# A change to a kernel

A Trainium2 kernel in raw Bass. Each change is traced through the code before it is run; then its result is given, and at the end why.

## The inputs

From the reference program:

~~~python
D_MODEL = 1024
BATCH = 1
SEQ = 2048
DEPTH = 1
CTX_LEN = 256
GRID_W = 64
D_MIX = D_MODEL
D_MLSTM = D_MIX // 2
D_HYENA = D_MIX - D_MLSTM
MLSTM_HEADS = 4
MLSTM_HEAD_DIM = D_MLSTM // MLSTM_HEADS
MLSTM_CHUNK = 64
N_GATES = 4 * MLSTM_HEADS
SHORT_CONV = 3
HYENA_ORDER = 2
FILTER_BANDS = 8
FILTER_EMB = 1 + 2 * FILTER_BANDS
FILTER_HIDDEN = 64
DECAY_TARGET = 1e-2
FAST_DECAY_PCT = 0.3
SLOW_DECAY_PCT = 1.5
MIN_DECAY = math.log(DECAY_TARGET) / SLOW_DECAY_PCT
MAX_DECAY = math.log(DECAY_TARGET) / FAST_DECAY_PCT
RMS_EPS = 1e-6
SPLIT_SIZES = [2 * D_MLSTM, D_MLSTM, D_MLSTM, D_MLSTM, N_GATES, (HYENA_ORDER + 1) * D_HYENA, D_HYENA]
D_IN = sum(SPLIT_SIZES)
kernel_name = "hybrid_mlstm_hyena_prefix_dit"
~~~

The reference program's inputs, by name, type and shape:

~~~text
x: float32 [1, 2048, 1024]
c: float32 [1, 1024]
ctx: float32 [1, 256, 1024]
c_ctx: float32 [1024]
w_mod: float32 [1, 1024, 3072]
b_mod: float32 [1, 3072]
pre_gain: float32 [1, 1024]
post_gain: float32 [1, 1024]
w_in: float32 [1, 1024, 4624]
b_gates: float32 [1, 16]
conv_qk_w: float32 [1, 3, 1024]
conv_qk_b: float32 [1, 1024]
mh_gain: float32 [1, 512]
hy_conv_w: float32 [1, 3, 1536]
hy_conv_b: float32 [1, 1536]
filt_w1: float32 [1, 17, 64]
filt_b1: float32 [1, 64]
filt_freq: float32 [1, 2, 64]
filt_w2: float32 [1, 64, 64]
filt_b2: float32 [1, 64]
filt_w3: float32 [1, 64, 1024]
filt_bias: float32 [1, 2, 512]
w_out: float32 [1, 1024, 1024]
~~~

## The kernel

This version passes the check below. Parts that the changes do not touch are left out, as marked.

~~~python
from collections import namedtuple
from contextlib import ExitStack
import math
import numpy as np
import concourse.bass as bass
from concourse import mybir
from concourse.alu_op_type import AluOpType as ALU
ACT = mybir.ActivationFunctionType
AX = mybir.AxisListType
F32 = mybir.dt.float32
F32R = mybir.dt.float32r
P = 128
D = 1024
KD = D // P
T_LAT, T_CTX = 2048, 256
T_ALL = T_CTX + T_LAT
NT_CTX, NT_LAT = T_CTX // P, T_LAT // P
NT = NT_CTX + NT_LAT
ROW = 64
HEADS = 4
# ... lines 21 to 38 left out
def sem_maker(nc, ctx):
    return lambda name: ctx.enter_context(nc.semaphore(name))
def mem_makers(nc, ctx):
    sb = lambda name, shape, dt=F32: ctx.enter_context(nc.sbuf_tensor(name, shape, dt))
    ps = lambda name, shape, dt=F32: ctx.enter_context(nc.psum_tensor(name, shape, dt))
    return sb, ps
def spread(src):
    return src.partition_broadcast(P)
# ... lines 47 to 65 left out
ROOT_D = float(math.sqrt(D))
N_MOD = 8
HC = HEADS * NT
QUARTER = 32
# ... lines 70 to 78 left out
X_AT = 32768
HANDED_BYTES = 81920
class Opening:
    def __init__(self, nc, ctx, base):
        sem = sem_maker(nc, ctx)
        at = lambda name, shape, offset, dt=F32: nc.alloc_sbuf_tensor_at(name, shape, dt, offset=base + offset)
        self.layer = at("layer", [P, 2, HALF_T], 0, F32R)
        self.w3 = at("w3", [P, 2 * P], 8192)
        self.w3_hi = at("w3_hi", [P, 2 * P], 9216, F32R)
        self.w3_lo = at("w3_lo", [P, 2 * P], 10240, F32R)
        self.fb = at("fb", [P, 2, P], 11264)
        self.window = at("window", [P, N2, P], 12288)
        self.xin = at("xin", [P, T_LAT], X_AT)
# ... lines 92 to 105 left out
def project(nc, d, s, svec, ident, hidden, opening):
    with ExitStack() as ctx:
        sb, ps = mem_makers(nc, ctx)
        sem = sem_maker(nc, ctx)
# ... lines 110 to 116 left out
        work = sb("work", [P, 3 * D])
# ... lines 118 to 122 left out
        modrow = [work[:, 2 * D + i * TILE:2 * D + (i + 1) * TILE] for i in range(2)]
        svec_wide = hidden[:, 0:KD * QUARTER].rearrange("p (k m) -> p k m", k=KD)
        quarters = hidden[:, KD * QUARTER:KD * QUARTER + 2]
        second = sb("second", [P, D])
# ... lines 127 to 134 left out
        power = sb("power", [P, 2])
# ... lines 136 to 142 left out
        gate_row, post_row = gate_rows[:, 0:D], gate_rows[:, D:2 * D]
# ... lines 144 to 156 left out
        rows = [work[:, 0:D], work[:, D:2 * D]] + \
            [stage[:, 2, :, :].rearrange("p k n -> p (k n)")[:, i * D:(i + 1) * D] for i in range(2)]
# ... lines 159 to 194 left out
        gate_in = sem("gate_in")
# ... lines 196 to 222 left out
        def _(sp):
            def load_x(j):
                src = d["ctx"][j * P:(j + 1) * P, :] if j < NT_CTX else d["x"][(j - NT_CTX) * P:(j - NT_CTX + 1) * P, :]
                sp.dma_start(rows[row_of(j)], src).then_inc(x_loaded[row_of(j)], 16)
# ... lines 227 to 263 left out
            def load_gate(c):
# ... lines 265 to 268 left out
                sp.dma_start(stage_g, d["w_mod"][N_MOD + c]).then_inc(gate_in, 16)
            def row_transfers(n):
# ... lines 271 to 282 left out
                if n == ENDS_OUT:
                    sp.wait_ge(dve_row, 6)
                    for dr in range(2):
                        end = P - 1 if dr == 0 else 0
                        sp.dma_start(s["small"][dr, 0], bsum[:, dr, end:end + 1]).then_inc(ends_out, 16)
                        sp.dma_start(s["small"][dr, 1], mrow[:, dr, end:end + 1]).then_inc(ends_out, 16)
                if n == CHAIN_IN:
                    sp.wait_ge(ends_out, 64)
                    for dr in range(2):
                        sp.dma_start(chain[:, dr, :, :], s["small"][dr, 0:2].rearrange("w (h c) -> h w c", h=HEADS))\
                          .then_inc(ends_in, 16)
                if n == MPREV_OUT:
                    sp.wait_ge(dve_row, 10)
                    for dr in range(2):
                        sp.dma_start(s["small"][dr, 2].rearrange("(h c) -> h c", h=HEADS), mp[:, dr, :])\
                          .then_inc(mprev_out, 16)
                if n == MPREV_IN:
                    sp.wait_ge(mprev_out, 32)
                    for dr in range(2):
                        sp.dma_start(mprev[:, dr:dr + 1], s["small"][dr, 2]).then_inc(mprev_in, 16)
# ... lines 303 to 306 left out
                if n == ROWS_OUT:
                    sp.wait_ge(dve_row, 13)
                    sp.wait_ge(act_row, 6)
                    for dr in range(2):
                        sp.dma_start(s["rows"][dr], mrow[:, dr, :]).then_inc(rows_out, 16)
                        sp.dma_start(s["small"][dr, 3], wcol[:, dr:dr + 1]).then_inc(rows_out, 16)
                if n == GATE_OUT:
                    sp.wait_ge(gate_row_step, 3)
                    sp.dma_start(s["gate"], gate_row).then_inc(gate_out, 16)
# ... lines 316 to 327 left out
            for n, (t0, width) in enumerate([CTX_T] + LAT_T, G0):
# ... lines 329 to 332 left out
            for i, (t, c0, width) in enumerate(pair_steps(NT)):
# ... lines 334 to 360 left out
            for g in range(2):
                load_after(13 + 2 * g, 1)
                for i, (t, c0, width) in enumerate(pair_steps(NT_LAT)):
                    if i == EDGE:
                        load_after(14 + 2 * g, 0)
                    store(bank_free, n + 1, s["ozh"][g, t, :, c0:c0 + width], n % 4, width)
# ... lines 367 to 385 left out
        def _(pe):
            def turn(j):
# ... lines 388 to 391 left out
                for k in range(KD):
                    mm = pe.transpose(turned_bank(j, k), rows[row_of(j)][:, k * P:(k + 1) * P], ident[:, :])
# ... lines 394 to 402 left out
            for c in range(N_MOD):
                pe.wait_ge(mod_loaded[c], 16)
                for k in range(KD):
                    at = k % 4 * QUARTER
                    mm = pe.matmul(bank[c // 2][at:at + QUARTER, c % 2 * SLOT:(c % 2 + 1) * SLOT], svec_wide[:, k, :],
# ... lines 408 to 450 left out
            for n, (t0, width) in enumerate([CTX_T] + LAT_T, G0):
# ... lines 452 to 462 left out
            def turn_rows():
                pe.wait_ge(act_row, 6)
                for dr in range(2):
                    for w, row in enumerate((arow, wsrow, emrow)):
# ... lines 467 to 470 left out
            for i, (t, c0, width) in enumerate(pair_steps(NT)):
                if i == EDGE:
                    weights(4)
                for c in GATE_SUMS.get(n, ()):
# ... lines 475 to 497 left out
            for g in range(2):
                weights(13 + 2 * g)
                for i, (t, c0, width) in enumerate(pair_steps(NT_LAT)):
# ... lines 501 to 515 left out
        def _(act):
            act.wait_ge(first_in, 32)
            act.activation(svec[:, :, :], cvec[:, :, :], ACT.Silu).then_inc(svec_ready, 1)
            def square(j):
                act.wait_ge(x_loaded[row_of(j)], 16 * rows_before(j))
                act.activation(h_lo[:, :, bass.ts(j, P)], rows[row_of(j)].rearrange("p (k t) -> p k t", k=KD),
                               ACT.Square, accum_out=sumsq[:, j:j + 1]).then_inc(ssq_ready, 1)
            def modulate(j):
                stream = int(j < NT_CTX)
# ... lines 525 to 602 left out
            for n, (t0, width) in enumerate([CTX_T] + LAT_T, G0):
# ... lines 604 to 623 left out
            for i, (t, c0, width) in enumerate(pair_steps(NT)):
# ... lines 625 to 654 left out
            for g, func in enumerate((ACT.Sigmoid, ACT.Silu)):
                split(14 + 2 * g, 0, g + 8, n)
                for i, (t, c0, width) in enumerate(pair_steps(NT_LAT)):
# ... lines 658 to 678 left out
        def _(pool):
            def root(j):
                pool.wait_ge(ssq_ready, j + 1)
                pool.tensor_tensor(rstd[:, j:j + 1], sumsq[:, j:j + 1], power[:, 1:2], ALU.add)\
                    .then_inc(eps_added, 1)
                pool.wait_ge(eps_added, j + 1)
                pool.tensor_tensor(rstd[:, j:j + 1], rstd[:, j:j + 1], power[:, 0:1], ALU.pow)\
# ... lines 686 to 691 left out
            pool.memset(power[:, 0:1], -0.5).then_inc(power_set, 1)
            pool.memset(power[:, 1:2], D * EPS).then_inc(power_set, 1)
# ... lines 694 to 706 left out
        def _(dve):
            def normalise(j):
                dve.wait_ge(rstd_ready, j + 1)
                dve.tensor_scalar(rows[row_of(j)], rows[row_of(j)], rstd[:, j:j + 1], None, ALU.mult)\
# ... lines 711 to 746 left out
            def modulate(j):
                stream = int(j < NT_CTX)
# ... lines 749 to 764 left out
            def taps(n, slot, c, r, width, blk, rows):
                dve.wait_ge(raw_ready, c + 1)
                dve.wait_ge(bank_free, n + 1)
                u = raw[r][:, 0:width].rearrange("p (a b) -> p a b", a=rows)
                y = res[slot][:, 0:width].rearrange("p (a b) -> p a b", a=rows)
                e = width // rows
# ... lines 771 to 799 left out
            def accumulate_gate(c):
                dve.wait_ge(gate_in, 16 * (c + 1))
# ... lines 802 to 907 left out
                                                    fcol[:, 2 * layer + 1:2 * layer + 2], ALU.add, ALU.mult)
                        if step == 1:
                            ins = dve.tensor_scalar(k, a, 1.0 / (2 * math.pi), MAGIC, ALU.mult, ALU.add)
                        elif step == 2:
                            ins = dve.tensor_scalar(k, k, -MAGIC, None, ALU.add)
                        elif step in (3, 4):
                            ins = dve.scalar_tensor_tensor(a, k, -(TWO_PI_A, TWO_PI_B)[step - 3], a, ALU.mult, ALU.add)
                        elif step == 5:
                            ins = dve.tensor_scalar(a, a, PI_DOWN, -PI_DOWN, ALU.min, ALU.max)
                        ins.then_inc(hid_step[j], 1)
            for i, done in enumerate((O0, O0 + NT_LAT, O0 + A_TILES, O0 + A_TILES + NT_LAT, Z0)):
                split(14 + i, i % 2, done)
                if i % 4 == 0:
                    reduced(i // 4)
            dve.wait_ge(opening.layer_hi, 2)
            layer, w3_hi = opening.layer, opening.w3_hi
            for e in range(2):
                high, low = (slice(h * HALF_P, (h + 1) * HALF_P) for h in (e, 1 - e))
                dve.tensor_tensor(layer[low, e, :], hidden[high, :], layer[high, e, :].bitcast(F32), ALU.subtract)\
                   .then_inc(opening.layer_lo, 1)
            dve.wait_ge(opening.w3_high, 1)
            dve.tensor_tensor(opening.w3_lo[:, :], opening.w3[:, :], w3_hi[:, :].bitcast(F32), ALU.subtract)\
               .then_inc(opening.w3_low, 1)
# ... lines 931 to 937 stand in the diff
        at = lambda name, shape, offset: nc.alloc_sbuf_tensor_at(name, shape, F32, offset=base + offset)
        self.kq = at("kq", [P, SLOTS, HEADS, P], 0)
        self.v1 = at("v1", [P, SLOTS, HEADS, V1], 8192)
        self.cols = at("cols", [P, 2, 3, HC], 16448)
        self.mpb = at("mpb", [P, 2, HC], 18176)
# ... lines 943 to 953 stand in the diff
    def load_kv(self, sp, s, c):
        slot = c % SLOTS
        sp.dma_start(self.kq[:, slot], s["k"][c]).then_inc(self.kv_in[slot], 16)
        sp.dma_start(self.v1[:, slot, :, 0:DH], s["v"][c].rearrange("p (h v) -> p h v", h=HEADS))\
          .then_inc(self.kv_in[slot], 16)
    def load(self, sp, d, s):
        self.load_kv(sp, s, 0)
        sp.dma_start(self.cols[:, :, :, :].rearrange("p d w r -> p (d w r)"), s["cols"]).then_inc(self.cols_in, 16)
        for dr in range(2):
            sp.dma_start(self.wc[:, dr, :], spread(s["small"][dr, 3])).then_inc(self.wc_in, 16)
        self.load_kv(sp, s, 1)
        sp.dma_start(self.gain[:, :], d["gaincol"]).then_inc(self.wo_in, 16)
        for half in range(2):
            cut = slice(half * HEADS, (half + 1) * HEADS)
# ... lines 968 to 976 stand in the diff
        sem = sem_maker(nc, ctx)
        y_hi = sb("y_hi", [P, KD, P], F32R)
        sb("early_m", [P, LAYER_BYTES // 4])
        yh = sb("yh", [P, 2, HEADS, P])
# ... lines 981 to 998 stand in the diff
        CB = sb("CB", [P, NT_LAT + 1, HEADS, V1])
        late = nc.alloc_sbuf_tensor_at("late", [P, 6 * D], F32, offset=early.raw_offset)
        y_lo = nc.alloc_sbuf_tensor_at("y_lo", [P, KD, P], F32R, offset=early.raw_offset + 4 * 6 * D)
        wib = nc.alloc_sbuf_tensor_at("wib", [P, 2, HEADS, P], F32, offset=early.raw_offset + 4 * 7 * D)
        x = late[:, 0:2 * D].rearrange("p (b n) -> p b n", b=2)
        E = late[:, 2 * D:3 * D].rearrange("p (d h t) -> p d h t", d=2, h=HEADS)
# ... lines 1005 to 1010 stand in the diff
        h = kw[:, 0, 0]
        yb = kw[:, 0, 1]
        squared_heads = kw[:, 1, 0]
        squared_out = [kw[:, 1, c].rearrange("p h t -> p (h t)") for c in range(2)]
        psS = ps("psS", [P, HEADS, P])
        psY = ps("psY", [P, HEADS, P])
        psK = [psS, psY]
        psN = ps("psN", [P, 4, TILE])[:, :, 0:2 * V1].rearrange("p (d a) (b v) -> p d a b v", d=2, b=2)
# ... lines 1019 to 1025 stand in the diff
        wo_low_h = sem("wo_low_h")
        kv_in = early.kv_in
        k_turned = sem("k_turned")
        kwf_ready = sem("kwf_ready")
        kwb_ready = sem("kwb_ready")
        uf_ready = sem("uf_ready")
        ub_ready = sem("ub_ready")
        cf_ready = sem("cf_ready")
        ub_taken = sem("ub_taken")
        cb_ready = sem("cb_ready")
        step_in = [sem(f"step_in{i}") for i in range(2)]
        fin_in = [sem(f"fin_in{i}") for i in range(2)]
# ... lines 1038 to 1044 stand in the diff
        q_scaled = sem("q_scaled")
        s_ready = sem("s_ready")
        p_ready = sem("p_ready")
        num_ready = sem("num_ready")
        den_step = sem("den_step")
        h_step = sem("h_step")
        h_ready = sem("h_ready")
        gated = sem("gated")
        zz_ready = sem("zz_ready")
        ssq_ready = sem("ssq_ready_m")
        guard_added = sem("guard_added")
        rinv_ready = sem("rinv_ready")
        y_ready = sem("y_ready")
        y_turned = sem("y_turned")
        ym_hi = sem("ym_hi")
        ym_lo = sem("ym_lo")
        yh_hi = sem("yh_hi")
        yh_lo = sem("yh_lo")
        hy_summed = sem("hy_summed")
        acc_ready = sem("acc_ready")
        squared = sem("squared_o")
        z_ready = sem("z_ready")
        root_step = sem("root_step")
        res_ready = sem("res_ready")
        block = ctx.enter_context(nc.Block())
        def column(dr, which, c, hd):
            return cols[:, dr, which, c + hd * NT:c + hd * NT + 1]
        def decay(dr, c, hd):
            return wc[:, dr, c + hd * NT:c + hd * NT + 1]
        def backward_done(c):
            return c + 1 if c < 2 else c
        def lat(n):
            return LAST - n
        def kv_slot(n):
            return (n + 1) % 2
        def steps_in(n):
            return (48 if n % 2 else 16) + 80 * (n // 2)
        def scaled_q(n):
            return z[:, 1].rearrange("p (d h t) -> p d h t", d=2, h=HEADS) if n == 1 else wib
        @block.sync
        def _(sp):
            def load_kv(c):
                sp.wait_ge(uf_ready, c - SLOTS + 1)
                sp.wait_ge(ub_ready, backward_done(c - SLOTS))
                early.load_kv(sp, s, c)
# ... lines 1090 to 1098 stand in the diff
                sp.wait_ge(ub_ready, backward_done(c))
                sp.dma_start(qT[:, kv_slot(n)], s["q"][lat(n)]).then_inc(step_in[n % 2], 16)
# ... lines 1101 to 1115 stand in the diff
                b = n % 2
                if n >= 2:
                    sp.wait_ge(yh_lo, n - 1)
                sp.dma_start(yh[:, b], s["y"][lat(n)]).then_inc(yh_in[b], 16)
            def load_x(n):
                b = n % 2
                if n < 2:
                    sp.wait_ge(wo_low_m, HEADS)
                sp.dma_start(x[:, b], d["x"][bass.ts(lat(n), P), :]).then_inc(x_in[b], 16)
            def store(n):
                b = n % 2
                sp.wait_ge(res_ready, n + 1)
# ... lines 1128 to 1147 stand in the diff
                if 0 < n < LAST:
                    load_step(n + 1)
                    load_fin(n + 1)
                    load_yh(n + 1)
                if n >= 2:
                    store(n - 2)
                if n < NT_LAT:
                    load_x(n)
            for b in range(2):
                sp.wait_ge(out_done[b], 16 * (NT_LAT // 2))
        @block.gpsimd
        def _(pool):
            pool.memset(v1[:, :, :, DH:V1], 1.0).then_inc(const_set, 1)
            pool.memset(power[:, 0, :], -0.5).then_inc(const_set, 1)
            pool.memset(power[:, 1, :], DH * EPS).then_inc(const_set, 1)
# ... lines 1163 to 1169 stand in the diff
                    pool.wait_ge(p_ready, n)
                else:
# ... lines 1172 to 1179 stand in the diff
            def scale_q(n, dr):
                pool.wait_ge(wi_ready, 2 * n + dr + 1)
                if n == 0:
                    pool.wait_ge(step_in[0], steps_in(0))
                w = scaled_q(n)[:, dr]
# ... lines 1185 to 1191 stand in the diff
                pool.tensor_tensor(zg[:, b], og[:, b], zg[:, b], ALU.mult).then_inc(zz_ready, 1)
            def head_root(n):
                b = n % 2
                pool.wait_ge(ssq_ready, n + 1)
                pool.tensor_tensor(rinv[:, b, :], ssq[:, b, :], power[:, 1, :], ALU.add).then_inc(guard_added, 1)
                pool.wait_ge(guard_added, n + 1)
                pool.tensor_tensor(rinv[:, b, :], rinv[:, b, :], power[:, 0, :], ALU.pow).then_inc(rinv_ready, 1)
            def out_root(n):
                b = n % 2
                if n >= 2:
                    pool.wait_ge(res_ready, n - 1)
                pool.wait_ge(squared, 2 * n + 2)
                pool.tensor_tensor(root[:, b:b + 1], sumsq[:, b, 0:1], sumsq[:, b, 1:2], ALU.add).then_inc(root_step, 1)
                pool.wait_ge(root_step, 3 * n + 1)
                pool.tensor_tensor(root[:, b:b + 1], root[:, b:b + 1], power_o[:, 1:2], ALU.add).then_inc(root_step, 1)
# ... lines 1207 to 1213 stand in the diff
                low_wo(k)
            cover(0)
            for dr in range(2):
                scale_q(0, dr)
            cover(1)
            for dr in range(2):
                scale_q(1, dr)
            for n in range(1, NT_LAT + 2):
                if 1 < n < NT_LAT:
                    scale_q(n, 0)
                if 0 < n <= NT_LAT:
                    gates(n - 1)
                if 1 < n < NT_LAT:
                    scale_q(n, 1)
                if 0 < n <= NT_LAT:
                    head_root(n - 1)
                if n + 1 < NT_LAT:
                    cover(n + 1)
                if n >= 2:
                    out_root(n - 2)
        @block.tensor
        def _(pe):
            def turn_k(c):
                pe.wait_ge(kv_in[c % SLOTS], 32 * (c // SLOTS) + 32)
# ... lines 1238 to 1268 left out
            def scores(n):
                slot = kv_slot(n)
                pe.wait_ge(step_in[n % 2], steps_in(n))
# ... lines 1272 to 1316 left out
            def turn_y(n):
                pe.wait_ge(y_ready, n + 1)
# ... lines 1319 to 1337 left out
        def _(act):
            act.wait_ge(early.cols_in, 16)
            def weigh_forward(c):
                act.wait_ge(k_turned, c + 1)
                if c >= 2:
                    act.wait_ge(uf_ready, c - 1)
                for hd in range(HEADS):
                    ins = act.activation(kw[:, c % 2, 0, hd, :], psK[c % 2][:, hd, :], ACT.Copy,
                                         scale=column(0, 1, c, hd))
                ins.then_inc(kwf_ready, 1)
            def take_backward(c):
                slot = {0: NT_LAT - 1, 1: NT_LAT}.get(c, c - 3)
                act.wait_ge(ub_ready, backward_done(c))
                act.copy(CB[:, slot].rearrange("p (a b) v -> p a b v", a=2), psN[:, 1]).then_inc(ub_taken, 1)
            def scale_gain():
                act.wait_ge(early.wo_in, 48)
                act.activation(gains[:, :], gain[:, :], ACT.Copy, scale=float(math.sqrt(DH))).then_inc(gains_ready, 1)
            def high_wo(k):
                act.wait_ge(early.wo_in, 48)
                if k < HEADS:
                    if k == 0:
                        act.wait_ge(early.y_out, 16 * GROUPS)
                    act.wait_ge(gains_ready, 1)
                    act.activation(w_hi[:, k, :], raw[:, k, :], ACT.Copy, scale=gains[:, k:k + 1])\
                       .then_inc(wo_high, 1)
                else:
                    act.copy(w_hi[:, k, :], raw[:, k, :]).then_inc(wo_high, 1)
            def inter(n, dr):
# ... lines 1366 to 1377 stand in the diff
                    ins = act.activation(scaled_q(n)[:, dr, hd, :], mb[:, b, dr, hd, :], ACT.Exp, scale=-1.0, bias=m)
                ins.then_inc(wi_ready, 1)
            def weights(n, dr):
                act.wait_ge(masked, 2 * n + dr + 1)
                for hd in range(HEADS):
                    ins = act.activation(E[:, dr, hd, :], E[:, dr, hd, :], ACT.Exp, scale=-1.0,
                                         bias=column(dr, 0, lat(n) + NT_CTX, hd))
                ins.then_inc(e_ready, 1)
            def squares(n):
                b = n % 2
                act.wait_ge(gated, n + 1)
                for hd in range(HEADS):
                    ins = act.activation(squared_heads[:, hd, :], og[:, b, hd, :], ACT.Square, accum_out=ssq[:, b, hd:hd + 1])
                ins.then_inc(ssq_ready, 1)
            def out_squares(n):
                b = n % 2
                act.wait_ge(acc_ready, n + 1)
                if n >= 2:
                    act.wait_ge(root_step, 3 * n - 3)
                act.wait_ge(ssq_ready, min(n + 2, NT_LAT))
                for c in range(2):
                    act.activation(squared_out[c], acc[:, c, :], ACT.Square, accum_out=sumsq[:, b, c:c + 1]).then_inc(squared, 1)
            def high_hyena(n):
                act.wait_ge(yh_in[n % 2], 16 * (n // 2) + 16)
                if n:
                    act.wait_ge(hy_summed, n)
                act.copy(y_hi[:, HEADS:KD, :], yh[:, n % 2]).then_inc(yh_hi, 1)
            def high_mlstm(n):
                act.wait_ge(y_turned, n + 1)
                if n:
                    act.wait_ge(acc_ready, n)
                act.copy(y_hi[:, 0:HEADS, :], psY[:, :, :]).then_inc(ym_hi, 1)
            for c in range(NT):
                if c < NT - 1:
                    weigh_forward(c)
                if c >= 1 and c - 1 != 2:
                    take_backward(c - 1)
# ... lines 1415 to 1421 stand in the diff
                    inter(0, c - (NT - 2))
            take_backward(NT - 1)
            high_hyena(0)
            for dr in range(2):
                inter(1, dr)
            for n in range(NT_LAT + 2):
                if 1 < n < NT_LAT:
                    for dr in range(2):
                        inter(n, dr)
                if 0 < n <= NT_LAT:
                    squares(n - 1)
                if 1 < n <= NT_LAT:
                    high_hyena(n - 1)
                if n + 1 < NT_LAT:
# ... lines 1436 to 1444 stand in the diff
            dve.wait_ge(early.cols_in, 16)
            def weigh_backward(c):
                if c < NT - 1:
                    dve.wait_ge(kwf_ready, c + 1)
                else:
                    dve.wait_ge(k_turned, c + 1)
                if c >= 2:
                    dve.wait_ge(ub_ready, backward_done(c - 2))
                w = cols[:, 1, 1, :].rearrange("p (h c) -> p h c", h=HEADS)[:, :, c:c + 1]
                dve.tensor_tensor(kw[:, c % 2, 1], psK[c % 2][:, :, :], w.to_broadcast([P, HEADS, P]), ALU.mult)\
                   .then_inc(kwb_ready, 1)
            def forward(c):
                dve.wait_ge(uf_ready, c + 1)
                if c == 0:
                    dve.tensor_copy(CF[:, 1].rearrange("p (a b) v -> p a b v", a=2), psN[:, 0]).then_inc(cf_ready, 1)
                    return
                dve.wait_ge(cf_ready, c)
                old = CF[:, 1] if c == 1 else CF[:, c - 2]
                for hd in range(HEADS):
                    ins = dve.scalar_tensor_tensor(CF[:, c - 1, hd, :], old[:, hd, :], decay(0, c, hd),
# ... lines 1465 to 1481 stand in the diff
                    dve.wait_ge(ub_taken, 2)
                else:
                    dve.wait_ge(ub_taken, NT - 1)
                    dve.wait_ge(cb_ready, done - 1)
                for hd in range(HEADS):
# ... lines 1487 to 1493 stand in the diff
                if n:
                    dve.wait_ge(gated, n)
                floor = cols[:, :, 2, :].rearrange("p d (h c) -> p d h c", h=HEADS)[:, :, :, c]
                floor = floor.rearrange("p d (a b) -> p d a b", a=2)
                size = psN[:, :, :, :, DH]
                dn = den[:, :, :].rearrange("p d (a b) -> p d a b", a=2)
                dve.scalar_tensor_tensor(dn, size, -1.0, floor, ALU.mult, ALU.max).then_inc(den_step, 1)
                dve.wait_ge(den_step, 3 * n + 1)
                dve.tensor_tensor(dn, size, dn, ALU.max).then_inc(den_step, 1)
                dve.wait_ge(den_step, 3 * n + 2)
                dve.reciprocal(den[:, :, :], den[:, :, :]).then_inc(den_step, 1)
                dve.wait_ge(den_step, 3 * n + 3)
                dve.tensor_tensor(h.rearrange("p (a b) v -> p a b v", a=2), psN[:, 0, :, :, 0:DH],
                                  dn[:, 0].unsqueeze(3).to_broadcast([P, 2, 2, DH]), ALU.mult).then_inc(h_step, 1)
                dve.wait_ge(h_step, n + 1)
                for hd in range(HEADS):
                    ins = dve.scalar_tensor_tensor(h[:, hd, :], psN[:, 1, hd // 2, hd % 2, 0:DH],
                                                   den[:, 1, hd:hd + 1], h[:, hd, :], ALU.mult, ALU.add)
                ins.then_inc(h_ready, 1)
            def products(n):
                dve.wait_ge(s_ready, n + 1)
                dve.wait_ge(e_ready, 2 * n + 2)
                if n:
                    dve.wait_ge(num_ready, n)
                for dr in range(2):
                    ins = dve.tensor_tensor(pm[:, dr], psS[:, :, :], E[:, dr], ALU.mult)
                ins.then_inc(p_ready, 1)
            def low_mlstm(n):
                dve.wait_ge(ym_hi, n + 1)
                dve.tensor_tensor(y_lo[:, 0:HEADS, :], psY[:, :, :], y_hi[:, 0:HEADS, :].bitcast(F32), ALU.subtract)\
                   .then_inc(ym_lo, 1)
            def low_hyena(n):
                dve.wait_ge(yh_hi, n + 1)
                if n == 0:
                    dve.wait_ge(wo_low_h, HEADS)
                dve.tensor_tensor(y_lo[:, HEADS:KD, :], yh[:, n % 2], y_hi[:, HEADS:KD, :].bitcast(F32), ALU.subtract)\
                   .then_inc(yh_lo, 1)
            def outputs(n):
                b = n % 2
                dve.wait_ge(rinv_ready, n + 1)
                dve.wait_ge(zz_ready, n + 1)
                if n:
                    dve.wait_ge(y_turned, n)
                dve.tensor_tensor(yb, zg[:, b], rinv[:, b, :].unsqueeze(2).to_broadcast([P, HEADS, DH]), ALU.mult)\
                   .then_inc(y_ready, 1)
            def gate_out(n):
                b = n % 2
# ... lines 1541 to 1547 stand in the diff
                    dve.tensor_tensor(z[:, b, cut], acc[:, c, :], gate[:, cut], ALU.mult).then_inc(z_ready, 1)
            def residual(n):
                b = n % 2
                dve.wait_ge(root_step, 3 * n + 3)
                dve.wait_ge(z_ready, 2 * n + 2)
                dve.wait_ge(x_in[b], 16 * (n // 2) + 16)
                dve.scalar_tensor_tensor(z[:, b], z[:, b], root[:, b:b + 1], x[:, b], ALU.mult, ALU.add)\
                   .then_inc(res_ready, 1)
            for n in range(NT_LAT + 2):
                if 0 < n <= NT_LAT:
                    heads_out(n - 1)
                if n >= 2:
                    low_mlstm(n - 2)
                if n < NT_LAT:
                    products(n)
                if n == 0:
                    low_hyena(0)
                if 1 < n <= NT_LAT:
                    low_hyena(n - 1)
                if n < LAST:
                    backward(lat(n) + NT_CTX, lat(n))
                if 0 < n <= NT_LAT:
                    outputs(n - 1)
                if n >= 2:
# ... lines 1572 to 1577 left out
F_TILES = N2 // 4
ROW_TILES = NQ // 4
W_TILES = N2 // 2
HALF_P = P // 2
# ... lines 1582 to 1607 left out
def back_tiles(o):
    rows, back = [(o, "back_rows", t) for t in range(ROW_TILES)], [(o, "back", t) for t in range(F_TILES)]
    return rows[0:4] + back[0:1] + rows[4:5] + back[1:2] + rows[5:6] + back[2:4]
# ... lines 1611 to 1632 left out
    tiles = in_time_tiles("P") + signal_tiles("P", "turn") + [("P", "norm", 0)] + signal_tiles(0, "x_outer")
    tiles += filter_outer_tiles("P") + [("P", "norm", 1)] + filter_rows_tiles("P") + inner_pairs("P", None)
# ... lines 1635 to 1652 left out
def placed(tiles, start, earlier):
    places, free, counts = {}, dict(earlier), {"act": 0, "dve": 0}
    for i, tile in enumerate(tiles):
        e, bank = taker(tile), bank_at(start + i)
        counts[e] += 1
        places[tile] = Place(i + 1, bank, e, counts[e], free.get(bank))
# ... lines 1659 to 1661 left out
IN_GROUP, LEFT_BY_GROUP = placed(GROUP, 0, LEFT)
IN_TAIL, _ = placed(TAIL, 0, LEFT)
assert LEFT == LEFT_BY_GROUP
def hyena(nc, d, s, ident, hidden, opening, early):
    with ExitStack() as ctx:
        sb, ps = mem_makers(nc, ctx)
        sem = sem_maker(nc, ctx)
# ... lines 1669 to 1679 left out
        assert nc.sbuf_base == early.raw_offset
# ... lines 1681 to 1684 left out
        assert nc.sbuf_base == early.raw_offset + HANDED_BYTES - X_AT
        x2 = sb("x2", [P, T_LAT])
# ... lines 1687 to 1722 left out
        y_out = early.y_out
        block = ctx.enter_context(nc.Block())
        def in_opening(g, tile):
            return tile[0] == "P" or g == 0
# ... lines 1727 to 1736 left out
        def wait_taken(engine, g, tile, groups_ago=0):
            at = IN_GROUP[tile] if groups_ago else place(g, tile)
            e = at.taken_by
            if in_opening(g, tile):
                engine.wait_ge(taken[e], at.count)
            else:
                wait_count(engine, taken[e], g, TAKEN[e], FIRST[e] + at.count - groups_ago * TAKEN[e])
# ... lines 1744 to 1746 left out
        def wait_bank(g, tile):
            at = place(g, tile)
            if at.before:
                e, n = at.before
# ... lines 1751 to 1754 left out
            return at.bank
        @block.sync
        def _(sp):
# ... lines 1758 to 1781 left out
            def body(g, ahead):
# ... lines 1783 to 1796 left out
                else:
                    early.load(sp, d, s)
# ... lines 1799 to 1826 left out
        def _(pe):
# ... lines 1828 to 1860 left out
            def inner_tile(g, u, stage, rows, src, t):
                wait_taken(pe, g, (u, rows, t))
# ... lines 1863 to 1891 left out
            def back_tile(g, o, t):
                wait_taken(pe, g, (o, "back_rows", (6 * t + 5) // 4))
                dst = bank[wait_bank(g, (o, "back", t))]
                for half in range(2):
                    for b in (0, 2, 1):
                        at = 2 * P * half + HALF_P * b
                        mm = pe.matmul(dst[:, at:at + P], Ai[:, 6 * t + 3 * half + b, :], back[:, b, :],
# ... lines 1899 to 1909 left out
                turn_tile(0, "P", xin, t)
# ... lines 1911 to 1922 left out
                outer_tile(0, ("P", "f_outer", t), f[:, 0], t)
# ... lines 1924 to 1927 left out
                inner_tile(0, "P", "f_inner", "f_rows", A2f, t)
# ... lines 1929 to 2080 left out
        def _(dve):
# ... lines 2082 to 2097 left out
            def weigh(g, u, loads):
                wait_count(dve, group_in, g, 32, 32 * loads)
                for t in range(W_TILES):
                    src = by_order[wait_filled(dve, g, (u, "in_time", t))]
                    at = slice(2 * t, 2 * t + 2)
                    dve.tensor_tensor(f[:, :, at, :].rearrange("p o n c -> p n o c"), src,
                                      window[:, at, :].unsqueeze(2).to_broadcast([P, 2, 2, P]),
# ... lines 2105 to 2138 left out
            def products(g, o, t):
# ... lines 2140 to 2142 left out
                src, at = by_four[wait_filled(dve, g, (o, "x_inner", t))], slice(4 * t, 4 * t + 4)
                re, im = slice(0, HALF_P), slice(HALF_P, P)
                dve.tensor_tensor(prod[:, at, :], src, H[:, 0, at, :], ALU.mult)
                dve.tensor_tensor(crossed[im, t % 2], src[re], H[re, 1, at, :], ALU.mult)
                dve.scalar_tensor_tensor(crossed[re, t % 2], src[im], -1.0, H[im, 1, at, :], ALU.mult, ALU.mult)\
# ... lines 2148 to 2197 left out
def build(nc, d, out, stages=("project", "hyena", "output")):
    scratch = {
        "gates": (P, T_ALL), "k": (NT, P, HEADS, P), "q": (NT_LAT, P, HEADS, P), "v": (NT, P, CH),
        "hy": (3 * GROUPS, P, T_LAT),
        "ozh": (2, NT_LAT, P, CH), "zh": (GROUPS, P, T_LAT), "rows": (2, HEADS * NT, P), "small": (2, 4, HEADS * NT),
        "gate": (1, D), "cols": (P, 6 * HC),
# ... lines 2204 to 2206 left out
    with ExitStack() as ctx:
        svec = ctx.enter_context(nc.sbuf_tensor("svec", [P, KD, 2], F32))
        ident = ctx.enter_context(nc.sbuf_tensor("ident", [P, P], F32))
        with nc.sbuf_tensor("hidden", [P, HALF_T], F32) as hidden:
            handed = nc.sbuf_base
            opening, early = Opening(nc, ctx, handed), Early(nc, ctx, handed)
            project(nc, d, s, svec, ident, hidden, opening)
            if "hyena" in stages:
                hyena(nc, d, s, ident, hidden, opening, early)
        if "output" in stages:
            mixer(nc, d, s, out, ident, early)
# ... lines 2218 to 2267 left out
def lay_out(a):
# ... lines 2269 to 2277 left out
    for kind in range(4):
        at = slice(32 * kind, 32 * kind + HEADS)
        w_gate[:, :, at] = g[:, kind * HEADS:(kind + 1) * HEADS].reshape(KD, P, HEADS).transpose(1, 0, 2)
        gbias[at, 0] = a["b_gates"][0, kind * HEADS:(kind + 1) * HEADS]
    wm = a["w_mod"][0].reshape(KD, P, 3 * D // SLOT, SLOT).transpose(2, 1, 0, 3)
# ... lines 2283 to 2290 left out
    before = row[:, None] <= row[None, :]
    far = np.float32(1e30)
    out = {
        "x": a["x"][0], "ctx": a["ctx"][0],
        "cvec": np.stack([columns(a["c"][0]), columns(a["c_ctx"])], 2),
        "w_mod": wm, "bmod": columns(a["b_mod"][0, :2 * D]), "bgate": a["b_mod"][0, 2 * D:][None],
# ... lines 2297 to 2299 left out
        "mask": np.stack([np.where(before, 0, far), np.where(before.T, 0, far)], 1).astype(np.float32),
# ... lines 2301 to 2307 left out
        "w_out": a["w_out"][0].reshape(KD, P, D).transpose(1, 0, 2),
    }
    return {k: np.ascontiguousarray(v) for k, v in out.items()}
def kernel(**inputs):
# ... lines 2312 to 2317 left out
    out = nc.dram_tensor("out", (T_LAT, D), F32, kind="ExternalOutput").ap()
    build(nc, d, out)
    r = run_bass_kernel_spmd(nc, [arrays], core_ids=[0])
    return r.results[0]["out"].reshape(1, T_LAT, D)
~~~

## The check

Each version is built for the chip and then run in the instruction-level simulator with its race detector on. The run must end, and the outputs must be finite and agree with the reference within bounds. A version can fail by a data race, a semaphore race, a deadlock, NaN or inf, wrong values, a read of memory that it has not written, or a refusal by the build. The simulator fills memory that was never written with NaN and refuses most reads of bytes that still belong to an earlier tile. The race detector takes semaphore waits and drains, with what follows from them, as order. Queue order serves between TensorE's matmuls and transposes, except in the row-tile case below; on another engine it does not order a compute instruction's write after an earlier compute instruction's read, whatever the distance. It also counts as data races, when nothing orders them, two engines on one PSUM bank and 32-partition quadrant, reads included; two matmuls from different row tiles of one tiling mode into one bank and quadrant; and two Pool instructions in which different Q7 cores both read or both write the same 16 partitions, the cores being counted from each operand's start partition. A wait on an engine's compute instruction covers its earlier compute instructions. Most reads of SBUF or PSUM bytes last written under another tensor's name are refused, padding included.

## Change 1, to the kernel above

~~~diff
--- before.py
+++ after.py
@@ -931,7 +931,13 @@
 V1 = DH + 1
 LAST = NT_LAT - 1
 SLOTS = 4
-HIGH_WO = (2, 3, 4, 5, 6, 7, 8, 9)
+HIGH_WO = {2: 4, 3: 5, 4: 6, 5: 7, 6: 1, 7: 2, 8: 3, 9: 0}
+WO_NTH = {k: i + 1 for i, k in enumerate(HIGH_WO.values())}
+STEPS_IN = 160
+BACKWARD_AT = 13
+def rows_of(s, dr, t):
+    src = s["rows"][dr].rearrange("(h c) t -> c h t", h=HEADS)
+    return spread(src[t + NT_CTX:t + NT_CTX + 1].rearrange("c h t -> (c h) t"))
 class Early:
     def __init__(self, nc, ctx, base):
         sem = sem_maker(nc, ctx)
@@ -943,11 +949,18 @@
         self.wc = at("wc", [P, 2, HC], 18752)
         self.mask = at("mask", [P, 2, P], 19328)
         self.gain = at("gain", [P, HEADS], 20352)
+        self.gains = at("gains", [P, HEADS], 20448)
+        self.power = at("power_m", [P, 2, HEADS], 20384)
+        self.power_o = at("power_o", [P, 2], 20416)
         self.raw_offset = base + X_AT
         self.raw = at("wo_raw", [P, KD, D], X_AT)
+        self.og = at("og", [P, 2, HEADS, P], X_AT + 32768)
+        self.zg = at("zg", [P, 2, HEADS, P], X_AT + 36864)
+        self.gate = at("gate", [P, D], X_AT + 40960)
+        self.mb = at("mb", [P, 2, 2, HEADS, P], X_AT + 45056)
         self.kv_in = [sem(f"kv_in{i}") for i in range(SLOTS)]
         self.wc_in = sem("wc_in")
-        self.mpb_in = sem("mpb_in")
+        self.steps_in = sem("first_steps_in")
         self.cols_in = sem("cols_in")
         self.wo_in = sem("wo_in")
         self.y_out = sem("y_out_h")
@@ -968,9 +981,15 @@
             sp.dma_start(self.raw[:, cut], d["w_out"][:, cut]).then_inc(self.wo_in, 16)
         self.load_kv(sp, s, 2)
         self.load_kv(sp, s, 3)
-        sp.dma_start(self.mask[:, :, :], d["mask"]).then_inc(self.mpb_in, 16)
+        sp.dma_start(self.mask[:, :, :], d["mask"]).then_inc(self.steps_in, 16)
         for dr in range(2):
-            sp.dma_start(self.mpb[:, dr, :], spread(s["small"][dr, 2])).then_inc(self.mpb_in, 16)
+            sp.dma_start(self.mpb[:, dr, :], spread(s["small"][dr, 2])).then_inc(self.steps_in, 16)
+        for dr in range(2):
+            sp.dma_start(self.mb[:, 0, dr], rows_of(s, dr, LAST)).then_inc(self.steps_in, 16)
+        for b in range(2):
+            sp.dma_start(self.og[:, b].rearrange("p h v -> p (h v)"), s["ozh"][0, LAST - b]).then_inc(self.steps_in, 16)
+            sp.dma_start(self.zg[:, b].rearrange("p h v -> p (h v)"), s["ozh"][1, LAST - b]).then_inc(self.steps_in, 16)
+        sp.dma_start(self.gate[:, :], spread(s["gate"][0])).then_inc(self.steps_in, 16)
 def mixer(nc, d, s, out, ident, early):
     with ExitStack() as ctx:
         sb, ps = mem_makers(nc, ctx)
@@ -981,18 +1000,13 @@
         kw = sb("kw", [P, 2, 2, HEADS, P])
         assert nc.sbuf_base == early.raw_offset
         sb("raw_m", [P, KD * D])
-        og = sb("og", [P, 2, HEADS, P])
-        zg = sb("zg", [P, 2, HEADS, P])
-        gate = sb("gate", [P, D])
-        gains = sb("gains", [P, HEADS])
+        sb("steps_m", [P, 3 * D])
+        sb("mb_m", [P, 2 * D])
         den = sb("den", [P, 2, HEADS])
         ssq = sb("ssq", [P, 2, HEADS])
         rinv = sb("rinv", [P, 2, HEADS])
         sumsq = sb("sumsq_o", [P, 2, 2])
         root = sb("root_o", [P, 2])
-        power = sb("power_m", [P, 2, HEADS])
-        power_o = sb("power_o", [P, 2])
-        mb = sb("mb", [P, 2, 2, HEADS, P])
         w_hi = sb("wo_hi", [P, KD, D], F32R)
         w_lo = sb("wo_lo", [P, KD, D], F32R)
         CF = sb("CF", [P, NT_LAT, HEADS, V1])
@@ -1005,6 +1019,8 @@
         pm = late[:, 3 * D:4 * D].rearrange("p (d h t) -> p d h t", d=2, h=HEADS)
         z = late[:, 4 * D:6 * D].rearrange("p (b n) -> p b n", b=2)
         raw, mask, gain = early.raw, early.mask, early.gain
+        og, zg, gate, mb = early.og, early.zg, early.gate, early.mb
+        gains, power, power_o = early.gains, early.power, early.power_o
         cols, mpb, wc = early.cols, early.mpb, early.wc
         kq, v1 = early.kq, early.v1
         kT, qT = kq[:, 0:2], kq[:, 2:4]
@@ -1019,7 +1035,6 @@
         acc = ps("acc", [P, 2, TILE])
         grown = [psN[:, 0], acc[:, :, 0:2 * V1].rearrange("p a (b v) -> p a b v", b=2)]
         const_set = sem("const_set")
-        gate_in = sem("gate_in_m")
         gains_ready = sem("gains_ready")
         wo_high = sem("wo_high")
         wo_low_m = sem("wo_low_m")
@@ -1038,7 +1053,6 @@
         yh_in = [sem(f"yh_in{i}") for i in range(2)]
         x_in = [sem(f"xo_in{i}") for i in range(2)]
         out_done = [sem(f"out_done{i}") for i in range(2)]
-        first_rows_in = sem("first_rows_in")
         masked = sem("masked")
         e_ready = sem("e_ready")
         wi_ready = sem("wi_ready")
@@ -1090,9 +1104,7 @@
             def load_rows(n):
                 b, t = n % 2, lat(n)
                 for dr in range(2):
-                    src = s["rows"][dr].rearrange("(h c) t -> c h t", h=HEADS)
-                    sp.dma_start(mb[:, b, dr], spread(src[t + NT_CTX:t + NT_CTX + 1].rearrange("c h t -> (c h) t")))\
-                      .then_inc(step_in[b] if n else first_rows_in, 16)
+                    sp.dma_start(mb[:, b, dr], rows_of(s, dr, t)).then_inc(step_in[b], 16)
             def load_first_q(n):
                 c = NT - 3 - n
                 sp.wait_ge(uf_ready, c + 1)
@@ -1101,15 +1113,14 @@
             def load_step(n):
                 b, t, slot = n % 2, lat(n), kv_slot(n)
                 sp.wait_ge(num_ready, n - 1)
+                load_rows(n)
                 sp.dma_start(kT[:, slot], s["k"][t + NT_CTX]).then_inc(step_in[b], 16)
                 sp.dma_start(qT[:, slot], s["q"][t]).then_inc(step_in[b], 16)
                 sp.dma_start(v1[:, slot, :, 0:DH], s["v"][t + NT_CTX].rearrange("p (h v) -> p h v", h=HEADS))\
                   .then_inc(step_in[b], 16)
-                load_rows(n)
             def load_fin(n):
                 b, t = n % 2, lat(n)
-                if n >= 2:
-                    sp.wait_ge(y_ready, n - 1)
+                sp.wait_ge(y_ready, n - 1)
                 sp.dma_start(og[:, b].rearrange("p h v -> p (h v)"), s["ozh"][0, t]).then_inc(fin_in[b], 16)
                 sp.dma_start(zg[:, b].rearrange("p h v -> p (h v)"), s["ozh"][1, t]).then_inc(fin_in[b], 16)
             def load_yh(n):
@@ -1128,20 +1139,13 @@
                 sp.dma_start(out[bass.ts(lat(n), P), :], z[:, b]).then_inc(out_done[b], 16)
             for c in range(SLOTS, NT):
                 load_kv(c)
-                if c == 5:
+                if c == 7:
                     sp.wait_ge(early.y_out, 16 * GROUPS)
                     load_yh(0)
-                    load_rows(0)
-                if c == 7:
+                if c == 9:
                     load_rows(1)
-                if c == 9:
-                    load_fin(0)
-                if c == 11:
-                    sp.dma_start(gate[:, :], spread(s["gate"][0])).then_inc(gate_in, 16)
                 if c == 13:
                     load_yh(1)
-                if c == 15:
-                    load_fin(1)
             load_first_q(1)
             load_first_q(0)
             for n in range(NT_LAT + 2):
@@ -1163,7 +1167,7 @@
             pool.memset(power_o[:, 0:1], -0.5).then_inc(const_set, 1)
             pool.memset(power_o[:, 1:2], D * EPS).then_inc(const_set, 1)
             pool.wait_ge(const_set, 5)
-            pool.wait_ge(early.mpb_in, 48)
+            pool.wait_ge(early.steps_in, STEPS_IN)
             def cover(n):
                 b = n % 2
                 if n:
@@ -1172,8 +1176,6 @@
                     pool.wait_ge(wo_low_m, HEADS)
                 if n:
                     pool.wait_ge(step_in[b], steps_in(n))
-                else:
-                    pool.wait_ge(first_rows_in, 32)
                 for dr in range(2):
                     pool.tensor_tensor(E[:, dr], mb[:, b, dr],
                                        mask[:, dr:dr + 1, :].to_broadcast([P, HEADS, P]), ALU.add).then_inc(masked, 1)
@@ -1185,7 +1187,8 @@
                 pool.tensor_tensor(w, w, qT[:, kv_slot(n)], ALU.mult).then_inc(q_scaled, 1)
             def gates(n):
                 b = n % 2
-                pool.wait_ge(fin_in[b], 32 * (n // 2) + 32)
+                if n >= 2:
+                    pool.wait_ge(fin_in[b], 32 * (n // 2))
                 pool.wait_ge(h_ready, n + 1)
                 pool.tensor_tensor(og[:, b], h, og[:, b], ALU.mult).then_inc(gated, 1)
                 pool.wait_ge(gated, n + 1)
@@ -1207,7 +1210,7 @@
                 pool.wait_ge(root_step, 3 * n + 2)
                 pool.tensor_tensor(root[:, b:b + 1], root[:, b:b + 1], power_o[:, 0:1], ALU.pow).then_inc(root_step, 1)
             def low_wo(k):
-                pool.wait_ge(wo_high, k + 1)
+                pool.wait_ge(wo_high, WO_NTH[k])
                 pool.tensor_tensor(w_lo[:, k, :], raw[:, k, :], w_hi[:, k, :].bitcast(F32), ALU.subtract)\
                     .then_inc(wo_low_h, 1)
             for k in range(HEADS, KD):
@@ -1366,12 +1369,10 @@
                 b = n % 2
                 if n:
                     act.wait_ge(step_in[b], steps_in(n))
-                else:
-                    act.wait_ge(first_rows_in, 32)
                 if n > 1:
                     act.wait_ge(num_ready, n)
                 else:
-                    act.wait_ge(early.mpb_in, 48)
+                    act.wait_ge(early.steps_in, STEPS_IN)
                     act.wait_ge(wo_low_h, HEADS)
                 for hd in range(HEADS):
                     m = mpb[:, dr, lat(n) + NT_CTX + hd * NT:lat(n) + NT_CTX + hd * NT + 1]
@@ -1415,7 +1416,7 @@
                 if c == 1:
                     scale_gain()
                 if c in HIGH_WO:
-                    high_wo(HIGH_WO.index(c))
+                    high_wo(HIGH_WO[c])
                 if c in (NT - 4, NT - 3):
                     weights(0, c - (NT - 4))
                 if c in (NT - 2, NT - 1):
@@ -1436,9 +1437,11 @@
                     weights(n + 1, 0)
                 if n >= 2:
                     out_squares(n - 2)
+                if n == 1:
+                    high_mlstm(0)
                 if n + 1 < NT_LAT:
                     weights(n + 1, 1)
-                if 0 < n <= NT_LAT:
+                if 1 < n <= NT_LAT:
                     high_mlstm(n - 1)
         @block.vector
         def _(dve):
@@ -1465,17 +1468,9 @@
                                                    grown[c % 2][:, hd // 2, hd % 2, :], ALU.mult, ALU.add)
                 ins.then_inc(cf_ready, 1)
             def low_wo(k):
-                dve.wait_ge(wo_high, k + 1)
+                dve.wait_ge(wo_high, WO_NTH[k])
                 dve.scalar_tensor_tensor(w_lo[:, k, :], raw[:, k, :], gains[:, k:k + 1],
                                          w_hi[:, k, :].bitcast(F32), ALU.mult, ALU.subtract).then_inc(wo_low_m, 1)
-            dve.wait_ge(early.wc_in, 32)
-            for c in range(NT):
-                if c != 2:
-                    weigh_backward(c)
-                if c:
-                    forward(c - 1)
-                if c - 1 in HIGH_WO[:HEADS]:
-                    low_wo(HIGH_WO.index(c - 1))
             def backward(c, slot):
                 done = {0: 1}.get(c, NT_LAT + 3 - c)
                 if c == 0:
@@ -1487,7 +1482,16 @@
                     ins = dve.scalar_tensor_tensor(CB[:, slot - 1, hd, :], CB[:, slot, hd, :], decay(1, c, hd),
                                                    CB[:, slot - 1, hd, :], ALU.mult, ALU.add)
                 ins.then_inc(cb_ready, 1)
-            backward(0, NT_LAT)
+            dve.wait_ge(early.wc_in, 32)
+            for c in range(NT):
+                if c != 2:
+                    weigh_backward(c)
+                if c:
+                    forward(c - 1)
+                if HIGH_WO.get(c - 1, KD) < HEADS:
+                    low_wo(HIGH_WO[c - 1])
+                if c == BACKWARD_AT:
+                    backward(0, NT_LAT)
             def heads_out(n):
                 c = lat(n) + NT_CTX
                 dve.wait_ge(num_ready, n + 1)
@@ -1541,7 +1545,7 @@
                 if n >= 2:
                     dve.wait_ge(out_done[b], 16 * (n // 2))
                 if n == 0:
-                    dve.wait_ge(gate_in, 16)
+                    dve.wait_ge(early.steps_in, STEPS_IN)
                 for c in range(2):
                     cut = slice(c * TILE, (c + 1) * TILE)
                     dve.wait_ge(squared, 2 * n + c + 1)
~~~

### Trace

1. Hunks in order.
   - HIGH_WO becomes a dict {2:4, 3:5, 4:6, 5:7, 6:1, 7:2, 8:3, 9:0}. WO_NTH, STEPS_IN=160, BACKWARD_AT=13 and `rows_of` are new.
   - Early gains `gains`, `power`, `power_o`, `og`, `zg`, `gate` and `mb` at fixed offsets. `mpb_in` becomes `steps_in`.
   - `load` adds DMAs into `mb[:,0]`, `og`, `zg` and `gate`.
   - mixer replaces its own allocations by `steps_m` and `mb_m`, aliases the Early tensors, and drops `gate_in` and `first_rows_in`.
   - SP: `load_rows` moves first in `load_step`, `load_fin` always waits, and the loads at c=5..15 are rearranged.
   - Pool, ACT and DVE waits move to `early.steps_in`. `gates` waits on `fin_in` only from n=2. `low_wo` waits WO_NTH.
   - `high_mlstm(0)` moves before `weights(2,1)`. `backward(0)` moves to c=13.

2. Bytes. `gain` ends at 20368, `power` is 20384..20416, `power_o` 20416..20424, `gains` 20448..20464: disjoint. The `raw_offset` assertion puts `early_m`+`yh`(4096)+`kw`(8192) in 32768 bytes, so `early_m` covers 20480. From X_AT: `og` 32768..36864, `zg` ..40960, `gate` ..45056, `mb` ..53248. `steps_m` is 12288 bytes (32768..45056) and `mb_m` is 8192 (45056..53248). The reservations match, and the total shrinks slightly.

3. Does `mb` leave the handed range? HANDED_BYTES-X_AT=49152, and `x2` starts there in hyena. `mb[:,0]` is 45056..49152 and ends exactly at that line. `mb[:,1]` overlaps the first 4096 bytes of `x2`. The early load writes only `self.mb[:, 0, dr]`. `mb[:,1]` is first written by `load_rows(1)` at c=9, in mixer, after SP's `wait_ge(early.y_out, 16 * GROUPS)` at c=7. An outstanding hyena store out of `x2` is covered.

4. What else lies on `x2` in mixer? `den`, `ssq`, `rinv`, `sumsq` and `root` start at 53248, and `w_hi[:,0]` spans roughly 53408..57504 against `x2`'s end 57344. `w_hi[:,0]` is written by `high_wo(0)`, now last, still under its `y_out` wait. `w_hi[:,4]` goes first at c=2 with no such wait: does it hit a store source? It and slices 1..3 lie past `x2`. Which tensor the y stores read is in left-out lines. `gains` and `power`, written early in mixer, lie below `x2`. `den` waits for `num_ready`, which follows the masks, hence `wo_low_m` 4, `wo_high` 8 and `y_out`. The printed lines show no conflict.

5. Early loads in hyena: are 32768..49152 past X_AT idle in the last group? `early.load` sits in the `else:` of `body`. The waits before it and the tensors at those bytes are left out, so this stays open. The DRAM sources `rows`, `ozh` and `gate` come from project, whose final waits are left out too. k and v from the same stage were already loaded at this place.

6. `steps_in` count: mask 16, mpb 32, mb 32, og+zg 64, gate 16, together 160. Every waiter uses 160, the full sum, so no partial completion can satisfy it; the Trainium skill's DMA page warns that only the full count means landed.

7. `step_in`: parity 1 gets rows 32 plus first q 16 = 48 for n=1. Parity 0 gets q 16 for n=0. Each `load_step` adds 32+48=80: n=2 needs 96, n=3 needs 128, n=15 needs 48+560=608, all matching `steps_in(n)`. Moving `load_rows` up keeps it behind `num_ready, n - 1`. For n=2 that means step 0's numerator is done, after `q_scaled` and `p_ready`, which follow `inter(0)` and `cover(0)` reading `mb[:,0]`.

8. `fin_in`: loads now begin at n=2. `gates(2)` waits 32 on parity 0, `gates(3)` 32 on parity 1, `gates(15)` 32*7=224, the seventh load of that parity. n=0 and 1 rely on Pool's 160 wait. `load_fin(2)` waits `y_ready` 1; that follows rinv, so ACT's squares of `og[:,0]` and DVE's read of `zg[:,0]` are finished. The last case, `load_fin(15)`, waits `y_ready` 14, step 13, same parity. DVE's gate read has its own 160 wait.

9. WO order: ACT increments for 4,5,6,7,1,2,3,0, so WO_NTH is 1..8 in that order. Pool k=4..7 waits 1..4. DVE acts at c=7..10: `HIGH_WO.get(6)`=1 waits 5, then 2 waits 6, 3 waits 7, 0 waits 8. Were gains written when DVE reads them? `high_wo(1)` waits `gains_ready`, and `wo_high` 5 follows it.

10. Reuse of `raw`: `E` lies on raw[:,2] and waits `wo_low_m` 4, all four DVE reads. `z` (4,5), `y_lo` (6) and `wib` (7) need Pool's reads; `inter` and `low_hyena` wait `wo_low_h` 4. x (0,1) waits `wo_low_m` 4, so k=0 coming last does no harm. `pm` (3) is written by DVE after its own low parts and the mask chain.

11. Deadlock at c=9/10? ACT at c=9 takes `weigh_forward(9)`, `take_backward(8)`, then `high_wo(0)` on `y_out`, stores already issued in hyena. DVE at c=10 waits `wo_high` 8 after `weigh_backward(10)`, whose `kwf_ready` 11 comes from ACT at c=10, already past `high_wo(0)`. No cycle. ACT's `weights(0,0)` at c=14 needs `cover(0)`, which needs c=10's low part.

12. `backward(0)` at c=13 waits `ub_taken` 2. `take_backward` 0 and 1 fill slots 15 and 16 and give counts 1 and 2; later takes fill 0..14. `cb_ready` 1 is still the first increment, and the `def` now precedes the loop.

13. `high_mlstm(0)` before `weights(2,1)`: could `y_turned` 1 need `e_ready` 6? It needs `outputs(0)` on DVE, behind `products(1)` (e_ready 4, given at n=0) and `backward`. `head_root(0)` and `gates(0)` need `h_ready` 1 and squares(0), issued earlier on ACT. `weights(2,0)` needs `cover(2)`, behind `products(1)` and `load_step(2)`. `products(2)` already stood behind `low_mlstm(0)`, so PE's turn cannot need step 2's numerator. The later loop runs 1..15 once each.

14. Values: `rows_of(s, dr, LAST)` indexes 17, the former t+NT_CTX. `ozh` indices 15 and 14 equal lat(0) and lat(1). Both PE and Pool operands stay in SBUF with unchanged shapes.

15. Weighing: no printed line shows a fault. The riskiest access is the early load into 32768..49152 past X_AT during hyena's last group. What closes it on the printed side is that `mb[:, 0]` alone is loaded and the assert at HANDED_BYTES bounds it below `x2`; the preceding wait is unseen. The remaining danger is a data race there. The forecast is a pass.

Verdict before the run: it passes the check (chance of passing: 75 in 100).

### Result

The version passed the check.

## Why change 1 passed

A near version read memory that it had not written, or went out of bounds:

~~~text
RuntimeError: Attempt to read data for sbuf tensor x2 (id: 62) accessed memory that's potentially conflicting with
  - power_m (line 42, 
~~~

From that version to this one:

~~~diff
--- before.py
+++ after.py
@@ -950,4 +950,7 @@
         self.mask = at("mask", [P, 2, P], 19328)
         self.gain = at("gain", [P, HEADS], 20352)
+        self.gains = at("gains", [P, HEADS], 20448)
+        self.power = at("power_m", [P, 2, HEADS], 20384)
+        self.power_o = at("power_o", [P, 2], 20416)
         self.raw_offset = base + X_AT
         self.raw = at("wo_raw", [P, KD, D], X_AT)
@@ -1000,5 +1003,4 @@
         sb("steps_m", [P, 3 * D])
         sb("mb_m", [P, 2 * D])
-        gains = sb("gains", [P, HEADS])
         den = sb("den", [P, 2, HEADS])
         ssq = sb("ssq", [P, 2, HEADS])
@@ -1006,6 +1008,4 @@
         sumsq = sb("sumsq_o", [P, 2, 2])
         root = sb("root_o", [P, 2])
-        power = sb("power_m", [P, 2, HEADS])
-        power_o = sb("power_o", [P, 2])
         w_hi = sb("wo_hi", [P, KD, D], F32R)
         w_lo = sb("wo_lo", [P, KD, D], F32R)
@@ -1021,4 +1021,5 @@
         raw, mask, gain = early.raw, early.mask, early.gain
         og, zg, gate, mb = early.og, early.zg, early.gate, early.mb
+        gains, power, power_o = early.gains, early.power, early.power_o
         cols, mpb, wc = early.cols, early.mpb, early.wc
         kq, v1 = early.kq, early.v1
~~~

The place most easily broken is the first work in the mixer. Pool starts with `pool.memset(power[:, 0, :], -0.5)` and its neighbours, with no printed wait before them, so those bytes must not lie under a hyena tensor still being read.

`x2` covers bytes 49152 to 57344 past `X_AT`. In the kernel before the change, `power` came after `og`, `zg`, `gate` and six small tensors. Unpadded, that is about 45192, below `x2`. The near version reserved `mb_m` (8192 bytes) first, which put `power_m` at about 53384, inside `x2`. The message names a read of `x2` against `power_m`. The reading instruction is not named; likely Pool's memset ran while hyena still read `x2`. `gains` sat at 53248 there, also inside, and `scale_gain`, which writes it, itself waits only on `wo_in` 48.

This version places `power_m` at 20384, `power_o` at 20416 and `gains` at 20448 of the handed region, ending at 20464 of 20480, so none touches `x2`. The later writers in `x2` carry waits: `load_rows(1)` and `high_wo(0)` follow `y_out`, and `den` follows the masks.

The rule is the message's and the stated check's: a tensor's bytes may not be taken over while it is still read under its own name. When the earlier use of 20384 to 20464 finished is in unprinted lines.

On a chip. No chip run of this version is shown, and a pass in the simulator leaves that open.

The trace in hindsight. The pass is reached mostly by sound reasons; step 4 decides it, with "`gains` and `power`, written early in mixer, lie below `x2`", which is exactly what the near version lacked. Step 15 names a different riskiest access, the early load in hyena, and does not single out the unguarded memsets. Step 2 checks the new small tensors only against their Early neighbours, not against Opening's `window`, which starts at 12288. The pass settles, for the simulator, the doubts of steps 4 and 5 about the y store source and the bytes the early loads take. Those two steps and step 3's covered `x2` store rested on left-out lines.

To carry over. When a reservation moves ahead of small tensors in a bump-allocated region, recompute the address of each later tensor and compare it with the previous stage's tensors, first for those written with no wait at the start of the next stage.
